# YOCO step with half-step FFNs, pooling mixer and sliding-window attention

A Trainium2 kernel in Tile, and a series of changes to it. Each change is traced through the code, then its result is given.

The kernel keeps 512 prompt tokens and 8 sample tokens as eight `x` tiles of 128 channels by 520 tokens, and runs four gated FFN calls, a windowed pooling mixer, a key/value projection, sliding-window attention with sinks and a final norm. Most large products split their operands into a high and a low float32r part and sum three matmuls per product in PSUM. `Weights` streams 256-column chunks by DMA into four `raw` slots and splits them into `wh` and `wl`, ahead of the matmuls that use them. ScalarE does copies, table functions and scaling, VectorE does the subtractions, masks, reductions and residual updates, and TensorE does matmuls and transposes into eight one-bank `ps` slots. Tile inserts the waits from the recorded reads and writes and gives a slot to a tile at its first write.

## The kernel

This version passes the check below.

~~~python
import math
from contextlib import ExitStack
import numpy as np
import concourse.bass as bass
import concourse.tile as tile
from concourse import mybir
from concourse.masks import make_identity
from concourse._compat import with_exitstack
F32 = mybir.dt.float32
F32R = mybir.dt.float32r
I32 = mybir.dt.int32
AF = mybir.ActivationFunctionType
ALU = mybir.AluOpType
AX = mybir.AxisListType
P = 128
D = 1024
KT = 8
FF = 2816
SP = 512
NS = 8
TOK = SP + NS
TW = TOK + NS
H = TOK // 2
PARTS = (8, 8, 6)
HD = 64
NB = SP // P
WINS = (2, 4, 8, 16)
EPS = 1e-5
PAST = 2048
NEG = -1.0e30
C_MASK = 0
C_COS = C_MASK + 512
C_SIN = C_COS + TOK
C_SEL = C_SIN + TOK
C_AB = C_SEL + 32
C_END = C_AB + 2
B_G = 0
B_S = 512
B_T = 520
B_W = 776
def shape_constants():
    c = np.zeros((P, C_END), np.float32)
    q = np.arange(P)[:, None]
    j = np.arange(256)[None, :]
    ok = (j > q) & (j <= q + P)
    c[:, C_MASK : C_MASK + 256] = np.where(ok & (j >= P), 0.0, NEG)
    c[:, C_MASK + 256 : C_MASK + 512] = np.where(ok, 0.0, NEG)
    pos = np.concatenate([np.arange(SP), np.full(NS, PAST)]).astype(np.float32)
    inv = np.power(500000.0, -np.arange(8) * (2.0 / 16)).astype(np.float32)
    ang = (inv[:, None] * pos[None, :]).astype(np.float32).astype(np.float64)
    cos, sin = np.cos(ang), np.sin(ang)
    c[:, C_COS : C_COS + TOK] = 1.0
    for h in (0, 64):
        c[h : h + 8, C_COS : C_COS + TOK] = cos
        c[h + 8 : h + 16, C_COS : C_COS + TOK] = cos
        c[h : h + 8, C_SIN : C_SIN + TOK] = -sin
        c[h + 8 : h + 16, C_SIN : C_SIN + TOK] = sin
    for gi, w in enumerate(WINS):
        for b in range(NS):
            for r in range(15 - (w - 1), 15):
                c[b * 15 + r, C_SEL + gi * NS + b] = 1.0
    c[:, C_AB] = 1.0
    c[120:, C_AB] = 0.0
    c[120:, C_AB + 1] = 1.0
    band = np.zeros((P, 4, B_W), np.float32)
    t = np.arange(P)[:, None]
    u = np.arange(256)[None, :]
    for gi, w in enumerate(WINS):
        win = (u >= t) & (u < t + w)
        band[:, gi, B_G + 128 : B_G + 384] = np.where(win, 1.0 / w, 0.0) - (u == t)
        cnt = np.minimum(w, u + 1).astype(np.float32)
        band[:, gi, B_T : B_T + 256] = np.where(win, 1.0 / cnt, 0.0) - (u == t)
        for b in range(NS):
            band[112 + b, gi, B_S + b] = 1.0 / w - 1.0
            band[120 + b, gi, B_S + b] = 1.0 / w
    return c, band
class Weights:
    def __init__(self, nc, rawp, splp, chunks_ahead, gran_ahead):
        self.nc, self.rawp, self.splp = nc, rawp, splp
        self.ca, self.ga = chunks_ahead, gran_ahead
        self.loads, self.grans = [], []
        self.nl = self.ns = self.ng = 0
        self.eng = 0
    def chunk(self, kt, dmas):
        self.loads.append([kt, dmas, None])
        return len(self.loads) - 1
    def granule(self, chunk, view):
        self.grans.append([chunk, view, None])
    def _load(self, i):
        while self.nl <= min(i, len(self.loads) - 1):
            kt, dmas, _ = self.loads[self.nl]
            raw = self.rawp.tile([P, KT, 256], F32, tag="raw", name=f"raw{self.nl}")
            for f in dmas:
                f(raw)
            self.loads[self.nl][2] = raw
            self.nl += 1
    def _split(self, i):
        nc = self.nc
        while self.ns <= min(i, len(self.grans) - 1):
            ch, view, _ = self.grans[self.ns]
            self._load(ch)
            kt, raw = self.loads[ch][0], self.loads[ch][2]
            src = view(raw)
            wh = self.splp.tile([P, KT, P], F32R, tag="wh", name=f"wh{self.ns}")
            wl = self.splp.tile([P, KT, P], F32R, tag="wl", name=f"wl{self.ns}")
            dh, dl = wh[:, :kt, :], wl[:, :kt, :]
            if len(src.shape) == 4:
                dh = dh.rearrange("p k (e d) -> p k e d", e=2)
                dl = dl.rearrange("p k (e d) -> p k e d", e=2)
            nc.scalar.activation(dh, src, AF.Copy)
            nc.vector.tensor_tensor(dl, src, dh.bitcast(F32), op=ALU.subtract)
            self.grans[self.ns][2] = (wh, wl)
            self._load(ch + self.ca)
            self.ns += 1
    def get(self):
        i = self.ng
        self._split(i)
        self.ng += 1
        return self.grans[i][2]
    def ahead(self):
        self._split(self.ng - 1 + self.ga)
@with_exitstack
def yoco_step(ctx, tc, ins, outs):
    nc = tc.nc
    (x_prompt, x_sample, state_pool, cache_k, cache_v, norm_g, w_gate, w_up, w_down, pool_w, pool_scale,
     kv_norm_g, w_kv, w_q, w_o, attn_sinks, final_norm_g, consts, bands) = ins
    y_prompt, y_sample, pool_prompt, pool_sample, k_win_p, v_win_p, k_win_s, v_win_s = outs
    V, S, T = nc.vector, nc.scalar, nc.tensor
    cp = ctx.enter_context(tc.tile_pool(name="cp", bufs=1))
    xp = ctx.enter_context(tc.tile_pool(name="xp", bufs=8))
    rawp = ctx.enter_context(tc.tile_pool(name="rawp", bufs=4))
    splp = ctx.enter_context(tc.tile_pool(name="splp", bufs=4))
    psp = ctx.enter_context(tc.tile_pool(name="psp", bufs=8, space=bass.MemoryType.PSUM))
    cnt = [0]
    def ps():
        cnt[0] += 1
        return psp.tile([P, 512], F32, tag="ps", name=f"ps{cnt[0]}")
    W = Weights(nc, rawp, splp, 2, 2)
    def plain(src3, kt, c):
        return W.chunk(kt, [lambda raw: nc.sync.dma_start(raw[:, :kt, :], src3[:, :, c * 256 : (c + 1) * 256])])
    def halves(ch, kt, n=2):
        return [(ch, lambda raw, j=j: raw[:, :kt, j * P : (j + 1) * P]) for j in range(n)]
    def plan_ffn(l, f):
        g3 = w_gate[l, f].rearrange("(k p) c -> p k c", p=P)
        u3 = w_up[l, f].rearrange("(k p) c -> p k c", p=P)
        d3 = w_down[l, f].rearrange("(k p) c -> p k c", p=P)
        t0 = 0
        for n in PARTS:
            for c in range(t0 // 2, (t0 + n) // 2):
                a = halves(plain(g3, KT, c), KT)
                b = halves(plain(u3, KT, c), KT)
                for g, u in zip(a, b):
                    W.granule(*g)
                    W.granule(*u)
            for c in range(4):
                for g in halves(plain(d3[:, t0 : t0 + n, :], n, c), n):
                    W.granule(*g)
            t0 += n
    plan_ffn(0, 0)
    plan_ffn(0, 1)
    kv3 = w_kv.rearrange("(k p) c -> p k c", p=P)
    for c in range(2):
        for g in halves(plain(kv3, KT, c), KT):
            W.granule(*g)
    plan_ffn(1, 0)
    wq5 = w_q[0].rearrange("(k p) (g e i d) -> p k g e i d", p=P, g=2, e=2, i=4)
    for t in range(0, 8, 2):
        gp, i = t // 4, t % 4
        def load_q(raw, gp=gp, i=i):
            r5 = raw.rearrange("p k (e i d) -> p k e i d", e=2, i=2)
            for e in range(2):
                nc.sync.dma_start(r5[:, :, e], wq5[:, :, gp, e, i : i + 2, :])
        ch = W.chunk(KT, [load_q])
        for j in range(2):
            W.granule(ch, lambda raw, j=j: raw.rearrange("p k (e i d) -> p k e i d", e=2, i=2)[:, :, :, j, :])
    wo5 = w_o[0].rearrange("(g e i d) c -> e d g i c", g=2, e=2, i=4)
    for c in range(4):
        def load_o(raw, c=c):
            for e in range(2):
                for g in range(2):
                    nc.sync.dma_start(
                        raw[e * 64 : (e + 1) * 64, g * 4 : g * 4 + 4, :],
                        wo5[e, :, g, :, c * 256 : (c + 1) * 256],
                    )
        for g in halves(W.chunk(KT, [load_o]), KT):
            W.granule(*g)
    plan_ffn(1, 1)
    ident = cp.tile([P, P], F32, name="ident")
    make_identity(nc, ident)
    ones = cp.tile([P, P], F32, name="ones")
    V.memset(ones, 1.0)
    acc = cp.tile([P, TW], F32, name="acc")
    V.memset(acc, 0.0)
    x = [cp.tile([P, TOK], F32, name=f"x{k}") for k in range(KT)]
    gT = cp.tile([P, 72], F32, name="gT")
    cst = cp.tile([P, C_END], F32, name="cst")
    sinks = cp.tile([P, 64], F32, name="sinks")
    nsinks = cp.tile([P, 64], F32, name="nsinks")
    sink_s = cp.tile([P, 2], F32, name="sink_s")
    with tc.tile_pool(name="ld", bufs=1) as ld:
        xs = ld.tile([NS, D], F32, name="xs")
        xt = ld.tile([P, NB, D], F32, name="xt")
        grow = ld.tile([72, P], F32, name="grow")
        xv = x_prompt[0].rearrange("(b p) c -> p b c", p=P)
        nc.scalar.dma_start(grow[0:48, :], norm_g.rearrange("l n (k p) -> (l n k) p", p=P))
        nc.scalar.dma_start(grow[48:56, :], kv_norm_g.rearrange("(k p) -> k p", p=P))
        nc.scalar.dma_start(grow[56:64, :], final_norm_g.rearrange("(k p) -> k p", p=P))
        nc.scalar.dma_start(grow[64:72, :], pool_scale.rearrange("l (k p) -> (l k) p", p=P))
        nc.scalar.dma_start(xs, x_sample[:, 0, :])
        for c in range(4):
            eng = nc.scalar if c % 2 else nc.sync
            eng.dma_start(xt[:, :, c * 256 : (c + 1) * 256], xv[:, :, c * 256 : (c + 1) * 256])
        W._load(2)
        nc.gpsimd.dma_start(cst, consts)
        nc.gpsimd.dma_start(
            sinks.rearrange("p (a b) -> p a b", a=4)[:, 0, :], attn_sinks.broadcast_to([P, 16])
        )
        for b in range(NS):
            nc.gpsimd.dma_start(sink_s[b * 16 : (b + 1) * 16, 0:1], attn_sinks.rearrange("l h -> h l"))
        nc.gpsimd.dma_start(pool_sample[0, :, 0:14, :], state_pool[0, :, 1:15, :])
        nc.gpsimd.dma_start(
            k_win_s[:, 0:127].rearrange("b s g d -> b s (g d)"), cache_k[:, 1:128].rearrange("b s g d -> b s (g d)")
        )
        nc.gpsimd.dma_start(
            v_win_s[:, 0:127].rearrange("b s g d -> b s (g d)"), cache_v[:, 1:128].rearrange("b s g d -> b s (g d)")
        )
        pg = ps()
        T.transpose(pg[:, :72], grow, ident[:72, :72])
        S.copy(gT, pg[:, :72])
        px = ps()
        for k in range(KT):
            T.transpose(px[:, k * NS : (k + 1) * NS], xs[:, k * P : (k + 1) * P], ident[:NS, :NS])
        for k in range(KT):
            V.tensor_copy(x[k][:, SP:TOK], px[:, k * NS : (k + 1) * NS])
        for k in range(KT):
            pk = ps()
            for b in range(NB):
                T.transpose(pk[:, b * P : (b + 1) * P], xt[:, b, k * P : (k + 1) * P], ident)
            V.tensor_copy(x[k][:, 0:SP], pk)
    def gcol(n, k):
        return gT[:, n * 8 + k : n * 8 + k + 1]
    N_KV, N_FIN, N_PS = 6, 7, 8
    r_tok = cp.tile([P, 8], F32, name="r_tok")
    R = cp.tile([P, TOK], F32, name="R")
    def square(k, tmp):
        tag, bufs = {"ff": ("g", 2), "pm": ("sq", 2), "at": ("rp0", 1)}[tmp.name[:2]]
        sq = tmp.tile([P, TOK], F32, tag=tag, name="sq", bufs=bufs)
        S.activation(sq, x[k], AF.Square)
        if k == 0:
            V.tensor_copy(acc[:, :TOK], sq)
        else:
            V.tensor_tensor(acc[:, :TOK], acc[:, :TOK], sq, op=ALU.add)
    def split_x(k, n):
        xh = xp.tile([P, TW], F32R, tag="xh", name="xh")
        xl = xp.tile([P, TW], F32R, tag="xl", name="xl")
        S.activation(xh[:, :TOK], x[k], AF.Copy, scale=gcol(n, k))
        V.scalar_tensor_tensor(
            xl[:, :TOK], x[k], gcol(n, k), xh[:, :TOK].bitcast(F32), op0=ALU.mult, op1=ALU.subtract
        )
        return xh, xl
    def rstd(broadcast=True):
        pss = ps()
        for t in range(5):
            lo = t * P if t < 4 else 400
            T.matmul(pss[:, t : t + 1], acc[:, lo : lo + P], ones[:, 0:1], start=True, stop=True)
        v = cp.tile([P, 5], F32, tag="nv", name="nv", bufs=2)
        y = cp.tile([P, 5], F32, tag="ny", name="ny", bufs=2)
        t1 = cp.tile([P, 5], F32, tag="nt", name="nt", bufs=2)
        V.tensor_scalar(v, pss[:, :5], 1.0 / D, EPS, op0=ALU.mult, op1=ALU.add)
        V.tensor_scalar(y.bitcast(I32), v.bitcast(I32), 1, None, op0=ALU.arith_shift_right)
        V.tensor_scalar(y.bitcast(I32), y.bitcast(I32), -1.0, float(0x5F3759DF), op0=ALU.mult, op1=ALU.add)
        for it in range(3):
            V.tensor_tensor(t1, y, y, op=ALU.mult)
            V.scalar_tensor_tensor(t1, t1, -0.5, v, op0=ALU.mult, op1=ALU.mult)
            o = r_tok[:, :5] if it == 2 else y
            V.scalar_tensor_tensor(o, t1, 1.5, y, op0=ALU.add, op1=ALU.mult)
        if broadcast:
            dg = cp.tile([P, 5, P], F32, tag="dg", name="dg")
            pr = ps()
            pr2 = ps()
            for t in range(4):
                V.tensor_scalar(dg[:, t, :], ident, r_tok[:, t : t + 1], None, op0=ALU.mult)
                T.matmul(pr[:, t * P : (t + 1) * P], ones, dg[:, t, :], start=True, stop=True)
            V.tensor_scalar(dg[:, 4, :NS], ident[:, 112:120], r_tok[:, 4:5], None, op0=ALU.mult)
            T.matmul(pr2[:, :NS], ones, dg[:, 4, :NS], start=True, stop=True)
            S.copy(R[:, :SP], pr)
            S.copy(R[:, SP:], pr2[:, :NS])
    def terms(w, xx):
        return ((w[0], xx[0]), (w[0], xx[1]), (w[1], xx[0]))
    def mm(jobs, mov, nk):
        for ks in (range(nk - 1), range(nk - 1, nk)):
            for w, banks in jobs:
                for k in ks:
                    for i, (a, b) in enumerate(terms(w, mov[k])):
                        for hf in range(2):
                            T.matmul(
                                banks[hf][:, :H],
                                a[:, k, :],
                                b[:, hf * H : (hf + 1) * H],
                                start=(k == 0 and i == 0),
                                stop=(k == nk - 1 and i == 2),
                            )
    def hcols(t, hf):
        return t[:, hf * H : (hf + 1) * H]
    def ffn(mov, do_rstd, after, tmp):
        t0 = 0
        for pi, n in enumerate(PARTS):
            hs = []
            for j in range(n):
                wg = W.get()
                pg = (ps(), ps())
                wu = W.get()
                pu = (ps(), ps())
                W.ahead()
                if pi == 0 and j == 0:
                    mm([(wg, pg), (wu, pu)], mov, KT)
                    do_rstd()
                else:
                    mm([(wg, pg)], mov, KT)
                    mm([(wu, pu)], mov, KT)
                g = tmp.tile([P, TOK], F32, tag="g", name="g")
                th = tmp.tile([P, TOK], F32, tag="th", name="th")
                u = tmp.tile([P, TOK], F32, tag="u", name="u")
                for hf in range(2):
                    V.tensor_tensor(hcols(g, hf), pg[hf][:, :H], hcols(R, hf), op=ALU.mult)
                S.activation(th, g, AF.Silu, scale=1.0)
                for hf in range(2):
                    V.tensor_tensor(hcols(u, hf), pu[hf][:, :H], hcols(R, hf), op=ALU.mult)
                V.tensor_tensor(u, th, u, op=ALU.mult)
                hh = tmp.tile([P, TOK], F32R, tag="hh", name="hh", bufs=8)
                hl = tmp.tile([P, TOK], F32R, tag="hl", name="hl", bufs=8)
                S.activation(hh, u, AF.Copy)
                V.tensor_tensor(hl, u, hh.bitcast(F32), op=ALU.subtract)
                hs.append((hh, hl))
            last = pi == len(PARTS) - 1
            for m0 in range(0, KT, 2):
                jobs = []
                for m in (m0, m0 + 1):
                    w = W.get()
                    jobs.append((w, (ps(), ps())))
                W.ahead()
                if m0 == 0:
                    mm(jobs, hs, n)
                for m, job in zip((m0, m0 + 1), jobs):
                    if m0:
                        mm([job], hs, n)
                    for hf in range(2):
                        V.scalar_tensor_tensor(
                            hcols(x[m], hf), job[1][hf][:, :H], 0.5, hcols(x[m], hf), op0=ALU.mult, op1=ALU.add
                        )
                    if last:
                        after(m, tmp)
            t0 += n
    def norm_after(n, lst):
        def f(k, tmp):
            lst.append(split_x(k, n))
            square(k, tmp)
        return f
    def ffn_pool():
        return tc.tile_pool(name="ff", bufs=2)
    mov0, mov1 = [], []
    with ffn_pool() as tmp:
        for k in range(KT):
            mov0.append(split_x(k, 0))
            square(k, tmp)
        ffn(mov0, rstd, norm_after(1, mov1), tmp)
    mov2 = []
    with tc.tile_pool(name="pm", bufs=2) as pm:
        wpr = rawp.tile([P, KT, 256], F32, tag="raw", name="wpr")
        nc.scalar.dma_start(wpr, pool_w[0].rearrange("g (k p) c -> p (g k) c", p=P))
        wph = pm.tile([P, KT, 256], F32R, name="wph", bufs=1)
        wpl = pm.tile([P, KT, 256], F32R, name="wpl", bufs=1)
        bdr = [rawp.tile([P, 2, B_W], F32, tag="raw", name=f"bdr{i}") for i in range(2)]
        bdh = pm.tile([P, 4, B_W], F32R, name="bdh", bufs=1)
        bdl = pm.tile([P, 4, 256], F32R, name="bdl", bufs=1)
        st = pm.tile([120, D], F32, name="st", bufs=1)
        for i in range(2):
            nc.scalar.dma_start(bdr[i], bands[:, 2 * i : 2 * i + 2, :])
        nc.scalar.dma_start(st, state_pool[0].rearrange("b r c -> (b r) c"))
        for a in range(2):
            sl = slice(a * 4, a * 4 + 4)
            S.activation(wph[:, sl, :], wpr[:, sl, :], AF.Copy)
            V.tensor_tensor(wpl[:, sl, :], wpr[:, sl, :], wph[:, sl, :].bitcast(F32), op=ALU.subtract)
        for gi in range(4):
            S.activation(bdh[:, gi, :], bdr[gi // 2][:, gi % 2, :], AF.Copy)
            V.tensor_tensor(
                bdl[:, gi, :],
                bdr[gi // 2][:, gi % 2, B_T : B_T + 256],
                bdh[:, gi, B_T : B_T + 256].bitcast(F32),
                op=ALU.subtract,
            )
        pst = ps()
        for k in range(KT):
            gi = k // 2
            T.matmul(
                pst[:, k * NS : (k + 1) * NS],
                st[:, k * P : (k + 1) * P],
                cst[:120, C_SEL + gi * NS : C_SEL + (gi + 1) * NS],
                start=True,
                stop=True,
            )
        sts = pm.tile([P, KT, NS], F32, name="sts", bufs=1)
        V.tensor_copy(sts, pst[:, : KT * NS].rearrange("p (k s) -> p k s", k=KT))
        for k in range(KT):
            xh, xl = mov1[k]
            V.tensor_copy(xh[:, TOK:TW], sts[:, k, :])
            V.tensor_tensor(xl[:, TOK:TW], sts[:, k, :], xh[:, TOK:TW].bitcast(F32), op=ALU.subtract)
        tok0 = (0, 128, 256, 384, 400)
        r5 = pm.tile([P, 1], F32, name="r5", bufs=1)
        def zt(gi):
            banks = [ps() for _ in range(3)]
            views = []
            for tau in range(5):
                o = banks[tau // 2][:, (tau % 2) * 256 : (tau % 2) * 256 + 256]
                views.append(o)
                n = 0
                for k in (2 * gi, 2 * gi + 1):
                    xh, xl = mov1[k]
                    s = slice(tok0[tau], tok0[tau] + P)
                    for a, b in ((xh, wph), (xh, wpl), (xl, wph)):
                        T.matmul(o, a[:, s], b[:, k, :], start=(n == 0), stop=(n == 5))
                        n += 1
            return views
        def zt_evac(views):
            zh = pm.tile([P, 5, 256], F32R, tag="zh", name="zh")
            zl = pm.tile([P, 5, 256], F32R, tag="zl", name="zl")
            for tau in range(5):
                rc = r_tok[:, tau : tau + 1] if tau < 4 else r5
                S.activation(zh[:, tau, :], views[tau], AF.Copy, scale=rc)
                V.scalar_tensor_tensor(
                    zl[:, tau, :], views[tau], rc, zh[:, tau, :].bitcast(F32), op0=ALU.mult, op1=ALU.subtract
                )
            return zh, zl
        def band(gi, zz):
            zh, zl = zz
            G = lambda c: bdh[:, gi, B_G + c : B_G + c + 256]
            t0h = bdh[:, gi, B_T : B_T + 256]
            for mi in range(2):
                m = 2 * gi + mi
                c = slice(mi * P, (mi + 1) * P)
                po = ps()
                pl = [(0, zh, t0h), (0, zl, t0h), (0, zh, bdl[:, gi, :]), (1, zh, G(0)), (1, zl, G(0))]
                pr = [(1, zh, G(256)), (1, zl, G(256)), (2, zh, G(128)), (2, zl, G(128)), (3, zh, G(0)), (3, zl, G(0))]
                for half, lst in ((0, pl), (1, pr)):
                    for i, (tau, z, b) in enumerate(lst):
                        T.matmul(
                            po[:, half * 256 : half * 256 + 256],
                            z[:, tau, c],
                            b,
                            start=(i == 0),
                            stop=(i == len(lst) - 1),
                        )
                pso = ps()
                bs = bdh[:, gi, B_S : B_S + NS]
                T.matmul(pso[:, :NS], zh[:, 4, c], bs, start=True, stop=False)
                T.matmul(pso[:, :NS], zl[:, 4, c], bs, start=False, stop=True)
                V.scalar_tensor_tensor(
                    x[m][:, SP:], pso[:, :NS], gcol(N_PS, m), x[m][:, SP:], op0=ALU.mult, op1=ALU.add
                )
                V.scalar_tensor_tensor(
                    x[m][:, :SP], po, gcol(N_PS, m), x[m][:, :SP], op0=ALU.mult, op1=ALU.add
                )
                mov2.append(split_x(m, 2))
                square(m, pm)
        hx = pm.tile([P, KT, P], F32, name="hx", bufs=1)
        for k in range(KT):
            S.activation(hx[:, k, 0:120], x[k][:, 400:520], AF.Copy, scale=gcol(1, k))
        z0 = zt(0)
        rstd(broadcast=False)
        z1 = zt(1)
        V.tensor_scalar(
            r5, r_tok[:, 4:5], cst[:, C_AB : C_AB + 1], cst[:, C_AB + 1 : C_AB + 2], op0=ALU.mult, op1=ALU.add
        )
        e0 = zt_evac(z0)
        e1 = zt_evac(z1)
        z2 = zt(2)
        band(0, e0)
        e2 = zt_evac(z2)
        z3 = zt(3)
        band(1, e1)
        e3 = zt_evac(z3)
        band(2, e2)
        band(3, e3)
        hrow = pm.tile([P, D], F32, name="hrow", bufs=1)
        for a in range(2):
            pt = ps()
            for k in range(4):
                T.transpose(pt[:120, k * P : (k + 1) * P], hx[:, a * 4 + k, 0:120], ident)
            S.activation(hrow[:120, a * 512 : (a + 1) * 512], pt[:120, :], AF.Copy, scale=r_tok[:120, 4:5])
        nc.gpsimd.dma_start(pool_prompt[0, 0], hrow[97:112, :])
        nc.gpsimd.dma_start(pool_sample[0, :, 14, :], hrow[112:120, :])
    movk, mov3 = [], []
    with ffn_pool() as tmp:
        ffn(mov2, rstd, norm_after(N_KV, movk), tmp)
    kvp = ctx.enter_context(tc.tile_pool(name="kvp", bufs=1))
    kTh = [kvp.tile([P, P + SP], F32R, name=f"kTh{g}") for g in range(2)]
    kTl = [kvp.tile([P, P + SP], F32R, name=f"kTl{g}") for g in range(2)]
    vh = kvp.tile([P, NB, 256], F32R, name="vh")
    vl = kvp.tile([P, NB, 256], F32R, name="vl")
    ktok = kvp.tile([NS, 256], F32, name="ktok")
    vtok = kvp.tile([NS, 256], F32, name="vtok")
    for g in range(2):
        V.memset(kTh[g][:, :P].bitcast(F32), 0.0)
        V.memset(kTl[g][:, :P].bitcast(F32), 0.0)
    swap = [i + 8 if i < 8 else i - 8 if i < 16 else i for i in range(32)]
    def rope(banks, cosr, sinr, pool):
        raw = pool.tile([P, TOK], F32, tag="rp0", name="rp0", bufs=1)
        sw = pool.tile([P, TOK], F32, tag="rp1", name="rp1", bufs=1)
        out = pool.tile([P, TOK], F32, tag="rp2", name="rp2", bufs=1)
        for hf in range(2):
            S.copy(hcols(raw, hf), banks[hf][:, :H])
            V.tensor_tensor(hcols(out, hf), banks[hf][:, :H], hcols(cosr, hf), op=ALU.mult)
        V.stream_shuffle(sw, raw, swap)
        V.tensor_tensor(sw, sw, sinr, op=ALU.mult)
        V.tensor_tensor(out, out, sw, op=ALU.add)
        return out
    with tc.tile_pool(name="kvt", bufs=1) as kvt:
        def kv_pass(after):
            ws = [W.get(), W.get()]
            W.ahead()
            banks = [(ps(), ps()) for _ in range(2)]
            for k in range(KT):
                for w, bk in zip(ws, banks):
                    for i, (a, b) in enumerate(terms(w, movk[k])):
                        for hf in range(2):
                            T.matmul(
                                bk[hf][:, :H],
                                a[:, k, :],
                                b[:, hf * H : (hf + 1) * H],
                                start=(k == 0 and i == 0),
                                stop=(k == KT - 1 and i == 2),
                            )
                after(k)
            return banks
        def kv_after_k(k):
            if k == 2:
                rstd()
        kb = kv_pass(kv_after_k)
        vb = kv_pass(lambda k: mov3.append(split_x(k, 3)))
        cosr = kvt.tile([P, TOK], F32, name="cosr")
        sinr = kvt.tile([P, TOK], F32, name="sinr")
        V.tensor_tensor(cosr, cst[:, C_COS : C_COS + TOK], R, op=ALU.mult)
        V.tensor_tensor(sinr, cst[:, C_SIN : C_SIN + TOK], R, op=ALU.mult)
        win = kvt.tile([P, 256], F32, name="win")
        pk = ps()
        for g in range(2):
            kT = rope(kb[g], cosr, sinr, kvt)
            S.activation(kTh[g][:, P:], kT[:, :SP], AF.Copy)
            V.tensor_tensor(kTl[g][:, P:], kT[:, :SP], kTh[g][:, P:].bitcast(F32), op=ALU.subtract)
            T.transpose(pk[:, g * P : (g + 1) * P], kT[:, 384:512], ident)
            T.transpose(pk[:NS, 256 + g * P : 256 + (g + 1) * P], kT[:, SP:], ident)
        S.copy(win, pk[:, :256])
        S.copy(ktok, pk[:NS, 256:512])
        nc.gpsimd.dma_start(k_win_p[0].rearrange("s g d -> s (g d)"), win)
        nc.gpsimd.dma_start(k_win_s[:, 127].rearrange("b g d -> b (g d)"), ktok)
        win2 = kvt.tile([P, 256], F32, name="win2")
        vT = [kvt.tile([P, TOK], F32, tag=f"vT{g}", name="vT") for g in range(2)]
        for g in range(2):
            for hf in range(2):
                V.tensor_tensor(hcols(vT[g], hf), vb[g][hf][:, :H], hcols(R, hf), op=ALU.mult)
        for b2 in range(2):
            pv = ps()
            for b in (2 * b2, 2 * b2 + 1):
                for g in range(2):
                    o = (b % 2) * 256 + g * P
                    T.transpose(pv[:, o : o + P], vT[g][:, b * P : (b + 1) * P], ident)
            pv3 = pv.rearrange("p (b c) -> p b c", b=2)
            o3 = slice(2 * b2, 2 * b2 + 2)
            S.activation(vh[:, o3, :], pv3, AF.Copy)
            V.tensor_tensor(vl[:, o3, :], pv3, vh[:, o3, :].bitcast(F32), op=ALU.subtract)
            if b2 == 1:
                V.tensor_copy(win2, pv[:, 256:512])
        nc.gpsimd.dma_start(v_win_p[0].rearrange("s g d -> s (g d)"), win2)
        pvs = ps()
        for g in range(2):
            T.transpose(pvs[:NS, g * P : (g + 1) * P], vT[g][:, SP:], ident)
        S.copy(vtok, pvs[:NS, :256])
        nc.gpsimd.dma_start(v_win_s[:, 127].rearrange("b g d -> b (g d)"), vtok)
    mov4 = []
    with ffn_pool() as tmp:
        ffn(mov3, lambda: None, norm_after(4, mov4), tmp)
    mov5, mov6 = [], []
    with tc.tile_pool(name="at", bufs=2) as at:
        s4 = sinks.rearrange("p (g i b e) -> p g i b e", g=2, i=4, b=4)
        sraw = at.tile([P, 16], F32, name="sraw", bufs=1)
        V.tensor_copy(sraw, sinks[:, 0:16])
        sr = sraw.rearrange("p (g e i) -> p g i e", g=2, e=2)
        for b in range(4):
            for g in range(2):
                V.tensor_copy(s4[:, g, :, b, :], sr[:, g])
        V.tensor_scalar(nsinks, sinks, -1.0, None, op0=ALU.mult)
        V.tensor_scalar(sink_s[:, 1:2], sink_s[:, 0:1], -1.0, None, op0=ALU.mult)
        cosq = at.tile([P, TOK], F32, name="cosq", bufs=1)
        sinq = at.tile([P, TOK], F32, name="sinq", bufs=1)
        qs = at.tile([P, KT, NS], F32, name="qs", bufs=1)
        oT = [at.tile([P, TOK], F32, name=f"oT{t}", bufs=1) for t in range(KT)]
        def window(b, cache, new, tag):
            w = at.tile([P, 256], F32, tag=tag, name=tag, bufs=2)
            nc.gpsimd.dma_start(w[0:127, :], cache[b, 1:128].rearrange("s g d -> s (g d)"))
            nc.gpsimd.dma_start(w[127:128, :], new[b : b + 1, :])
            return w
        def q_mm(t):
            w = W.get()
            banks = (ps(), ps())
            W.ahead()
            mm([(w, banks)], mov4, KT)
            return banks
        def q_evac(t, banks):
            qT = rope(banks, cosq, sinq, at)
            qh = at.tile([P, SP], F32R, tag="qh", name="qh")
            ql = at.tile([P, SP], F32R, tag="ql", name="ql")
            S.activation(qh, qT[:, :SP], AF.Copy)
            V.tensor_tensor(ql, qT[:, :SP], qh.bitcast(F32), op=ALU.subtract)
            V.tensor_copy(qs[:, t, :], qT[:, SP:])
            return qh, ql
        def scores(t, qq, bs):
            gp = t // 4
            qh, ql = qq
            mx = at.tile([P, 4], F32, tag="mx", name="mx")
            nm = at.tile([P, 4], F32, tag="nm", name="nm")
            es = at.tile([P, 4], F32, tag="es", name="es")
            den = at.tile([P, 4], F32, tag="den", name="den")
            sms = []
            c0 = t * 8 + bs[0] * 2
            pe = (ps(), ps())
            for bi, b in enumerate(bs):
                for e in range(2):
                    rows = slice(e * 64, e * 64 + 64)
                    o = pe[e][:, bi * 256 : (bi + 1) * 256]
                    qc = slice(b * P, (b + 1) * P)
                    kc_ = slice(b * P, b * P + 256)
                    T.matmul(o, qh[rows, qc], kTh[gp][rows, kc_], start=True, stop=False)
                    T.matmul(o, ql[rows, qc], kTh[gp][rows, kc_], start=False, stop=False)
                    T.matmul(o, qh[rows, qc], kTl[gp][rows, kc_], start=False, stop=True)
            for bi, b in enumerate(bs):
                sm = at.tile([P, 512], F32, tag="sm", name="sm", bufs=4)
                mk = C_MASK if b == 0 else C_MASK + 256
                for e in range(2):
                    V.tensor_tensor_reduce(
                        out=sm[:, e * 256 : (e + 1) * 256],
                        in0=pe[e][:, bi * 256 : (bi + 1) * 256],
                        in1=cst[:, mk : mk + 256],
                        op0=ALU.add,
                        op1=ALU.max,
                        scale=1.0,
                        scalar=NEG,
                        accum_out=mx[:, bi * 2 + e : bi * 2 + e + 1],
                    )
                sms.append(sm)
            V.scalar_tensor_tensor(nm, mx, -1.0, nsinks[:, c0 : c0 + 4], op0=ALU.mult, op1=ALU.min)
            V.tensor_tensor(es, sinks[:, c0 : c0 + 4], nm, op=ALU.add)
            S.activation(es, es, AF.Exp)
            for i in range(4):
                sl = sms[i // 2][:, (i % 2) * 256 : (i % 2) * 256 + 256]
                S.activation(sl, sl, AF.Exp, bias=nm[:, i : i + 1], accum_out=den[:, i : i + 1])
            V.tensor_tensor(den, den, es, op=ALU.add)
            V.reciprocal(den, den)
            for i in range(4):
                sl = sms[i // 2][:, (i % 2) * 256 : (i % 2) * 256 + 256]
                V.tensor_scalar(sl, sl, den[:, i : i + 1], None, op0=ALU.mult)
            return sms
        def attend(t, bs, sms):
            gp = t // 4
            po = ps()
            for bi, b in enumerate(bs):
                kts = (1,) if b == 0 else (0, 1)
                pt = ps()
                for kt in kts:
                    for e in range(2):
                        T.transpose(
                            pt[:, kt * 256 + e * P : kt * 256 + (e + 1) * P],
                            sms[bi][:, e * 256 + kt * P : e * 256 + (kt + 1) * P],
                            ident,
                        )
                c = slice(kts[0] * 256, 512)
                pth = at.tile([P, 512], F32R, tag="pth", name="pth")
                ptl = at.tile([P, 512], F32R, tag="ptl", name="ptl")
                S.activation(pth[:, c], pt[:, c], AF.Copy)
                V.tensor_tensor(ptl[:, c], pt[:, c], pth[:, c].bitcast(F32), op=ALU.subtract)
                n = 0
                for kt in kts:
                    kb_ = b - 1 + kt
                    kc_ = slice(kt * 256, kt * 256 + 256)
                    vs = slice(gp * P, (gp + 1) * P)
                    for a, p_ in ((vh, pth), (vl, pth), (vh, ptl)):
                        T.matmul(
                            po[:, bi * 256 : (bi + 1) * 256],
                            a[:, kb_, vs],
                            p_[:, kc_],
                            start=(n == 0),
                            stop=(n == 3 * len(kts) - 1),
                        )
                        n += 1
            po3 = po.rearrange("p (b e q) -> p b e q", b=2, e=2)
            for e in range(2):
                rows = slice(e * 64, e * 64 + 64)
                dst = oT[t][rows, bs[0] * P : (bs[1] + 1) * P].rearrange("p (b q) -> p b q", b=2)
                S.copy(dst, po3[rows, :, e, :])
        pend = None
        b0 = q_mm(0)
        rstd()
        V.scalar_tensor_tensor(cosq, cst[:, C_COS : C_COS + TOK], 0.125, R, op0=ALU.mult, op1=ALU.mult)
        V.scalar_tensor_tensor(sinq, cst[:, C_SIN : C_SIN + TOK], 0.125, R, op0=ALU.mult, op1=ALU.mult)
        qcur = q_evac(0, b0)
        for t in range(KT):
            if t + 1 < KT:
                nb = q_mm(t + 1)
            sA = scores(t, qcur, (0, 1))
            if pend is not None:
                attend(t - 1, (2, 3), pend)
            if t + 1 < KT:
                qnext = q_evac(t + 1, nb)
            pend = scores(t, qcur, (2, 3))
            attend(t, (0, 1), sA)
            if t + 1 < KT:
                qcur = qnext
        pS = (ps(), ps())
        for b in range(NS):
            pk = ps()
            kc = window(b, cache_k, ktok, "kc")
            for g in range(2):
                T.transpose(pk[:, g * P : (g + 1) * P], kc[:, g * P : (g + 1) * P], ident)
            kTs = at.tile([P, 256], F32, tag="kTs", name="kTs")
            V.tensor_copy(kTs, pk[:, :256])
            for g in range(2):
                for e in range(2):
                    rows = slice(e * 64, e * 64 + 64)
                    c0 = b * 8 + g * 4
                    T.matmul(
                        pS[e][:, c0 : c0 + 4],
                        kTs[rows, g * P : (g + 1) * P],
                        qs[rows, g * 4 : g * 4 + 4, b],
                        start=True,
                        stop=True,
                    )
        sT = at.tile([P, P], F32, tag="sT", name="sT")
        for e in range(2):
            V.tensor_copy(
                sT.rearrange("p (a e i) -> p a e i", e=2, i=4)[:, :, e, :],
                pS[e][:, :64].rearrange("p (a i) -> p a i", i=4),
            )
        attend(KT - 1, (2, 3), pend)
        pS2 = ps()
        T.transpose(pS2[:, :P], sT, ident)
        smx = at.tile([P, 4], F32, name="smx", bufs=1)
        pr = at.tile([P, P], F32, name="pr", bufs=1)
        V.tensor_reduce(smx[:, 0:1], pS2[:, :P], axis=AX.X, op=ALU.max)
        V.scalar_tensor_tensor(smx[:, 1:2], smx[:, 0:1], -1.0, sink_s[:, 1:2], op0=ALU.mult, op1=ALU.min)
        S.activation(pr, pS2[:, :P], AF.Exp, bias=smx[:, 1:2], accum_out=smx[:, 2:3])
        S.activation(smx[:, 3:4], sink_s[:, 0:1], AF.Exp, bias=smx[:, 1:2])
        V.tensor_tensor(smx[:, 2:3], smx[:, 2:3], smx[:, 3:4], op=ALU.add)
        V.reciprocal(smx[:, 2:3], smx[:, 2:3])
        V.tensor_scalar(pr, pr, smx[:, 2:3], None, op0=ALU.mult)
        pS3 = ps()
        T.transpose(pS3[:, :P], pr, ident)
        prT = at.tile([P, P], F32, name="prT", bufs=1)
        V.tensor_copy(prT, pS3[:, :P])
        pO = ps()
        for b in range(NS):
            vc = window(b, cache_v, vtok, "vc")
            for g in range(2):
                c0 = b * 16 + g * 8
                T.matmul(
                    pO[:, c0 : c0 + 8], vc[:, g * P : (g + 1) * P], prT[:, c0 : c0 + 8], start=True, stop=True
                )
        pO5 = pO[:, :P].rearrange("p (b t e i) -> p t e i b", b=NS, t=2, e=2)
        for t in range(KT):
            for e in range(2):
                rows = slice(e * 64, e * 64 + 64)
                V.tensor_copy(oT[t][rows, SP:], pO5[rows, t // 4, e, t % 4, :])
        for t in range(KT):
            oh = xp.tile([P, TW], F32R, tag="xh", name="oh")
            ol = xp.tile([P, TW], F32R, tag="xl", name="ol")
            S.activation(oh[:, :TOK], oT[t], AF.Copy)
            V.tensor_tensor(ol[:, :TOK], oT[t], oh[:, :TOK].bitcast(F32), op=ALU.subtract)
            mov5.append((oh, ol))
        for m in range(KT):
            w = W.get()
            banks = (ps(), ps())
            W.ahead()
            mm([(w, banks)], mov5, KT)
            for hf in range(2):
                V.tensor_tensor(hcols(x[m], hf), banks[hf][:, :H], hcols(x[m], hf), op=ALU.add)
            square(m, at)
    for m in range(KT):
        mov6.append(split_x(m, 5))
    fin = ctx.enter_context(tc.tile_pool(name="fin", bufs=1))
    xg = []
    with ffn_pool() as tmp:
        def final_after(k, tmp):
            square(k, tmp)
        ffn(mov6, rstd, final_after, tmp)
    with tc.tile_pool(name="yo", bufs=1) as yo:
        xg = [yo.tile([P, TOK], F32, name=f"xg{k}") for k in range(KT)]
        for k in range(KT):
            S.activation(xg[k], x[k], AF.Copy, scale=gcol(N_FIN, k))
        rstd(broadcast=False)
        for t in range(5):
            lo, n = (t * P, P) if t < 4 else (400, 120)
            yt = yo.tile([P, D], F32, tag="yt", name="yt", bufs=3)
            for a in range(2):
                pt = ps()
                for k in range(4):
                    T.transpose(pt[:n, k * P : (k + 1) * P], xg[a * 4 + k][:, lo : lo + n], ident)
                if a:
                    S.activation(yt[:n, 512:], pt[:n, :], AF.Copy, scale=r_tok[:n, t : t + 1])
                else:
                    V.tensor_scalar(yt[:n, :512], pt[:n, :], r_tok[:n, t : t + 1], None, op0=ALU.mult)
            if t < 4:
                (nc.sync if t % 2 else nc.scalar).dma_start(y_prompt[0, t * P : (t + 1) * P, :], yt)
            else:
                nc.sync.dma_start(y_sample[:, 0, :], yt[112:120, :])
_INS = ['x_prompt', 'x_sample', 'state_pool', 'cache_k_win', 'cache_v_win', 'norm_g', 'ffn_w_gate', 'ffn_w_up',
        'ffn_w_down', 'pool_w', 'pool_scale', 'kv_norm_g', 'w_kv', 'w_q', 'w_o', 'attn_sinks', 'final_norm_g']
_OUTS = [((1, 512, 1024), 'float32'), ((8, 1, 1024), 'float32'), ((1, 1, 15, 1024), 'float32'),
         ((1, 8, 15, 1024), 'float32'), ((1, 128, 4, 64), 'float32'), ((1, 128, 4, 64), 'float32'),
         ((8, 128, 4, 64), 'float32'), ((8, 128, 4, 64), 'float32')]
def kernel(**inputs):
    import concourse.bacc as _bacc
    import concourse.tile as _tile
    from concourse.bass_utils import run_bass_kernel_spmd as _run
    nc = _bacc.Bacc("TRN2", target_bir_lowering=False, num_devices=1)
    arrays, args = {}, []
    c, band = shape_constants()
    given = {name: np.ascontiguousarray(inputs[name]) for name in _INS}
    given["consts"], given["bands"] = c, band
    for name, a in given.items():
        arrays[f"in_{name}_dram"] = a
        args.append(nc.dram_tensor(f"in_{name}_dram", a.shape, mybir.dt.from_np(a.dtype), kind="ExternalInput").ap())
    outs = []
    for i, (shape, dtype) in enumerate(_OUTS):
        dt = mybir.dt.from_np(np.dtype(dtype))
        outs.append(nc.dram_tensor(f"out_{i}_dram", shape, dt, kind="ExternalOutput").ap())
    with _tile.TileContext(nc) as tc:
        yoco_step(tc, args, outs)
    r = _run(nc, [arrays], core_ids=[0])
    return tuple(r.results[0][f"out_{i}_dram"] for i in range(len(_OUTS)))
~~~

## The check

Each version is built for the chip and then run in the instruction-level simulator with its race detector on. The run must end, and the outputs must be finite and agree with the reference within bounds. A version can fail by a data race (a PSUM bank conflict among them), a semaphore race, a deadlock, NaN or inf, wrong values, a read of memory that it has not written, or a refusal by the build. The simulator fills memory that was never written with NaN and refuses most reads of bytes that still belong to an earlier tile. Tile gives a tile its slot at its first write; tiles of one tag take their slots in the order in which the code first writes them, while other ready work may be reordered; a deadlock over slots is found when the kernel is built.

## Change 1, to the kernel above

~~~diff
--- before.py
+++ after.py
@@ -346,7 +346,7 @@
                         mm([job], hs, n)
                     for hf in range(2):
                         V.scalar_tensor_tensor(
-                            hcols(x[m], hf), job[1][hf][:, :H], 0.5, hcols(x[m], hf), op0=ALU.mult, op1=ALU.add
+                            hcols(x[m], hf), job[1][hf][:, :H], 0.25, hcols(x[m], hf), op0=ALU.mult, op1=ALU.add
                         )
                     if last:
                         after(m, tmp)
~~~

The factor that multiplies each down-projection result before it is added to `x[m]` in `ffn` goes from 0.5 to 0.25, while the activation that forms `u` stays `AF.Silu`. Two things are to be checked: whether the product in `u`, as split into `hh` and `hl`, carries the factor of two that 0.25 presumes, and whether the `x` that all `ffn` calls leave yields outputs within the bounds.

`V.tensor_tensor(hcols(g, hf), pg[hf][:, :H], hcols(R, hf), op=ALU.mult)` leaves the normalised gate in `g`, and `S.activation(th, g, AF.Silu, scale=1.0)` writes g·sigmoid(g) to `th`. `V.tensor_tensor(u, th, u, op=ALU.mult)` multiplies this by the up projection. `hh` is a copy of `u` and `hl` is `u` minus `hh`, so the pair sums to `u` with factor one. The down weights are split into `wh` and `wl` with no scale either. No factor of two reaches `job[1][hf]`.

The update therefore adds 0.25 of the down projection, where the kernel above adds 0.5 of the same quantity. `ffn` is called four times, so `x` loses half of four contributions. The first loss is already in `hx`, which feeds `pool_prompt` and `pool_sample`; all of them reach the final `x[k]` behind `y_prompt` and `y_sample`.

`rstd` supplies one number per token. Since x + 0.25d is not a multiple of x + 0.5d, normalising does not bring the direction back, and `y_prompt` and `y_sample` leave the bounds.

Verdict: it gives wrong values.

Result: the version gave wrong values.

~~~text
output 0 (1, 512, 1024): relative error 2.302e-01 (under 2e-2 is asked for); farthest at (0, 465, 247): 1.3934277296066284 for 0.20739567279815674
output 1 (8, 1, 1024): relative error 2.226e-01 (under 2e-2 is asked for); farthest at (4, 0, 784): 0.8099690675735474 for 1.772369146347046
output 2 (1, 1, 15, 1024): relative error 1.440e-01 (under 2e-2 is asked for); farthest at (0, 0, 5, 528): -1.0955687761306763 for -0.4777870774269104
output 3 (1, 8, 15, 1024): relative error 3.609e-02 (under 2e-2 is asked for); farthest at (0, 4, 14, 110): 0.15588045120239258 for 0.6940805912017822
output 4 (1, 128, 4, 64): relative error 1.808e-01 (under 2e-2 is asked for); farthest at (0, 33, 0, 56): 1.4795690774917603 for 0.7321627736091614
[cut]
~~~

## Change 2, to the kernel above

~~~diff
--- before.py
+++ after.py
@@ -323,10 +323,11 @@
                 u = tmp.tile([P, TOK], F32, tag="u", name="u")
                 for hf in range(2):
                     V.tensor_tensor(hcols(g, hf), pg[hf][:, :H], hcols(R, hf), op=ALU.mult)
-                S.activation(th, g, AF.Silu, scale=1.0)
+                S.activation(th, g, AF.Tanh, scale=0.5)
                 for hf in range(2):
                     V.tensor_tensor(hcols(u, hf), pu[hf][:, :H], hcols(R, hf), op=ALU.mult)
-                V.tensor_tensor(u, th, u, op=ALU.mult)
+                V.scalar_tensor_tensor(g, th, 1.0, g, op0=ALU.add, op1=ALU.mult)
+                V.tensor_tensor(u, g, u, op=ALU.mult)
                 hh = tmp.tile([P, TOK], F32R, tag="hh", name="hh", bufs=8)
                 hl = tmp.tile([P, TOK], F32R, tag="hl", name="hl", bufs=8)
                 S.activation(hh, u, AF.Copy)
~~~

The gate's `AF.Silu` is replaced by `AF.Tanh` of half the gate, with `(th + 1) * g` written back into `g` and multiplied into `u`; the residual factor stays 0.5. Two things are to be checked: whether the scale of the new `u` matches the 0.5 applied at the update of `x[m]`, and whether `g` still holds the gate when the in-place product reads it.

`S.activation(th, g, AF.Tanh, scale=0.5)` gives tanh(g/2), which equals 2·sigmoid(g) − 1. `V.scalar_tensor_tensor(g, th, 1.0, g, op0=ALU.add, op1=ALU.mult)` forms (th + 1)·g, which is 2·g·sigmoid(g), twice the SiLU of the gate. `V.tensor_tensor(u, g, u, op=ALU.mult)` carries this two into `u`, and `hh` and `hl` sum to `u` without scaling. The update of `x[m]` still multiplies by 0.5, so each call adds 1.0 of the down projection, where the kernel above adds 0.5.

The two `hcols(g, hf)` products write `g`, the activation reads it, and the in-place product reads `th`, so it waits until the activation has finished reading `g`. Its input and output name the same elements in the same order, and each element is read before its own result replaces it. `g` still holds the gate there, and the factor is exactly two.

All four `ffn` calls double their contribution to `x`. The per-token `rstd` cannot turn x + d into x + 0.5d, so wrong values reach the outputs.

Verdict: it gives wrong values.

Result: the version gave wrong values.

~~~text
output 0 (1, 512, 1024): relative error 3.933e-01 (under 2e-2 is asked for); farthest at (0, 46, 961): -1.3855102062225342 for 0.551827073097229
output 1 (8, 1, 1024): relative error 3.809e-01 (under 2e-2 is asked for); farthest at (4, 0, 784): 3.461313247680664 for 1.772369146347046
output 2 (1, 1, 15, 1024): relative error 2.503e-01 (under 2e-2 is asked for); farthest at (0, 0, 7, 621): 0.8915611505508423 for 2.0399177074432373
output 3 (1, 8, 15, 1024): relative error 6.293e-02 (under 2e-2 is asked for); farthest at (0, 4, 14, 469): 1.218254566192627 for 0.3189173638820648
output 4 (1, 128, 4, 64): relative error 3.199e-01 (under 2e-2 is asked for); farthest at (0, 61, 1, 1): -0.4167458117008209 for -1.8933653831481934
[cut]
~~~

## Change 3, to the kernel above

~~~diff
--- before.py
+++ after.py
@@ -504,9 +504,9 @@
         V.memset(kTl[g][:, :P].bitcast(F32), 0.0)
     swap = [i + 8 if i < 8 else i - 8 if i < 16 else i for i in range(32)]
     def rope(banks, cosr, sinr, pool):
-        raw = pool.tile([P, TOK], F32, tag="rp0", name="rp0", bufs=1)
-        sw = pool.tile([P, TOK], F32, tag="rp1", name="rp1", bufs=1)
-        out = pool.tile([P, TOK], F32, tag="rp2", name="rp2", bufs=1)
+        raw = pool.tile([P, TOK], F32, tag="rp0", name="rp0")
+        sw = pool.tile([P, TOK], F32, tag="rp1", name="rp1")
+        out = pool.tile([P, TOK], F32, tag="rp2", name="rp2")
         for hf in range(2):
             S.copy(hcols(raw, hf), banks[hf][:, :H])
             V.tensor_tensor(hcols(out, hf), banks[hf][:, :H], hcols(cosr, hf), op=ALU.mult)
~~~

The three tiles of `rope` drop `bufs=1` and take the default of the pool passed in, one for `kvt` and two for `at`. Two things are to be checked: whether SBUF has room for second slots of `rp0`, `rp1` and `rp2` in `at` beside all open pools, and whether tag `rp0` stays consistent with `square`, which asks for it in `at` with `bufs=1`.

In the kernel above `at` needs 60,416 B per partition, of which the three `rope` tags take 3 × 2,080 B. Second slots add 6,240 B and make 66,656 B. The other open pools take 31,840 B (`cp`), 33,792 (`xp`), 32,768 (`rawp`), 32,768 (`splp`) and 20,480 (`kvp`), together 151,648 B. Of about 208 KiB usable, about 61,200 B remain. The second slots do not fit, which is one fault.

`q_evac` calls `rope(banks, cosq, sinq, at)`, which asks for tag `rp0` without `bufs` and so registers it with the default of `at`, two. After the output projection `square(m, at)` looks up `"at": ("rp0", 1)` and calls `tmp.tile([P, TOK], F32, tag=tag, name="sq", bufs=bufs)` with `bufs` equal to 1. One tag shares one set of slots, so it cannot have both counts.

The conflict is met at that `tile` call, while the code of the `at` block is still being traced. The size of `at` is complete only after its last tile has been asked for, so the tag stops the build first.

Verdict: the build refuses it.

Result: the version was refused by the build.

~~~text
AssertionError: In a pool, same tags must have the same bufs, align_bytes and offset, but bufs 1 != 2 or align_bytes 32 != 32 or offset None != None for rp0
  line 835, in kernel: yoco_step(tc, args, outs)
  line 784, in yoco_step: square(m, at)
  line 247, in square: sq = tmp.tile([P, TOK], F32, tag=tag, name="sq", bufs=bufs)
~~~

## Change 4, to the kernel above

~~~diff
--- before.py
+++ after.py
@@ -323,10 +323,11 @@
                 u = tmp.tile([P, TOK], F32, tag="u", name="u")
                 for hf in range(2):
                     V.tensor_tensor(hcols(g, hf), pg[hf][:, :H], hcols(R, hf), op=ALU.mult)
-                S.activation(th, g, AF.Silu, scale=1.0)
+                S.activation(th, g, AF.Tanh, scale=0.5)
                 for hf in range(2):
                     V.tensor_tensor(hcols(u, hf), pu[hf][:, :H], hcols(R, hf), op=ALU.mult)
-                V.tensor_tensor(u, th, u, op=ALU.mult)
+                V.scalar_tensor_tensor(g, th, 1.0, g, op0=ALU.add, op1=ALU.mult)
+                V.tensor_tensor(u, g, u, op=ALU.mult)
                 hh = tmp.tile([P, TOK], F32R, tag="hh", name="hh", bufs=8)
                 hl = tmp.tile([P, TOK], F32R, tag="hl", name="hl", bufs=8)
                 S.activation(hh, u, AF.Copy)
@@ -346,7 +347,7 @@
                         mm([job], hs, n)
                     for hf in range(2):
                         V.scalar_tensor_tensor(
-                            hcols(x[m], hf), job[1][hf][:, :H], 0.5, hcols(x[m], hf), op0=ALU.mult, op1=ALU.add
+                            hcols(x[m], hf), job[1][hf][:, :H], 0.25, hcols(x[m], hf), op0=ALU.mult, op1=ALU.add
                         )
                     if last:
                         after(m, tmp)
@@ -632,7 +633,6 @@
                     T.matmul(o, qh[rows, qc], kTh[gp][rows, kc_], start=True, stop=False)
                     T.matmul(o, ql[rows, qc], kTh[gp][rows, kc_], start=False, stop=False)
                     T.matmul(o, qh[rows, qc], kTl[gp][rows, kc_], start=False, stop=True)
-            for bi, b in enumerate(bs):
                 sm = at.tile([P, 512], F32, tag="sm", name="sm", bufs=4)
                 mk = C_MASK if b == 0 else C_MASK + 256
                 for e in range(2):
~~~

The gate is computed through `AF.Tanh` with a residual factor of 0.25, and `scores` merges its two loops so each block's mask-and-max follows its own matmuls. Two things are to be checked: whether the second block's `start=True` matmuls into `pe[e]` leave the first block's columns intact and apart from their reads, and whether 0.25 matches the scale of `(th + 1) * g` in `u`.

For `bi` 0 the matmuls fill columns 0:256 of `pe[0]` and `pe[1]`, and for `bi` 1 columns 256:512 of the same two banks. The Trainium skill, page "PSUM — Partial Sum Buffer", states that a first matmul clears the written-bits of its whole bank but leaves the data. The first block's group has already ended with `start=False, stop=True`, and no later matmul of this call accumulates onto columns 0:256, so the cleared bits change nothing.

The reductions of block 0 read the bank that the matmuls of block 1 write. Tile serialises accesses of two engines to one bank of a tile, so block 1 waits for those reads. They wait for matmuls and for an `mx` and an `sm` slot; the last reader of the earlier `mx` and the `attend` that reads the earlier `sm` are both written before this call. No circle forms.

`th` holds tanh(g/2), so (th + 1)·g is 2·g·sigmoid(g). `u` and its split `hh`, `hl` carry this two into the down projection, and 0.25 × 2 = 0.5, the half-step that the kernel above adds to `x[m]`.

Verdict: it passes the check.

Result: the version passed the check.

## Change 5, on top of change 4

~~~diff
--- before.py
+++ after.py
@@ -243,8 +243,7 @@
     r_tok = cp.tile([P, 8], F32, name="r_tok")
     R = cp.tile([P, TOK], F32, name="R")
     def square(k, tmp):
-        tag, bufs = {"ff": ("g", 2), "pm": ("sq", 2), "at": ("rp0", 1)}[tmp.name[:2]]
-        sq = tmp.tile([P, TOK], F32, tag=tag, name="sq", bufs=bufs)
+        sq = tmp.tile([P, TOK], F32, tag="sq", name="sq")
         S.activation(sq, x[k], AF.Square)
         if k == 0:
             V.tensor_copy(acc[:, :TOK], sq)
@@ -505,9 +504,9 @@
         V.memset(kTl[g][:, :P].bitcast(F32), 0.0)
     swap = [i + 8 if i < 8 else i - 8 if i < 16 else i for i in range(32)]
     def rope(banks, cosr, sinr, pool):
-        raw = pool.tile([P, TOK], F32, tag="rp0", name="rp0", bufs=1)
-        sw = pool.tile([P, TOK], F32, tag="rp1", name="rp1", bufs=1)
-        out = pool.tile([P, TOK], F32, tag="rp2", name="rp2", bufs=1)
+        raw = pool.tile([P, TOK], F32, tag="rp0", name="rp0")
+        sw = pool.tile([P, TOK], F32, tag="rp1", name="rp1")
+        out = pool.tile([P, TOK], F32, tag="rp2", name="rp2")
         for hf in range(2):
             S.copy(hcols(raw, hf), banks[hf][:, :H])
             V.tensor_tensor(hcols(out, hf), banks[hf][:, :H], hcols(cosr, hf), op=ALU.mult)
@@ -595,11 +594,16 @@
         sinq = at.tile([P, TOK], F32, name="sinq", bufs=1)
         qs = at.tile([P, KT, NS], F32, name="qs", bufs=1)
         oT = [at.tile([P, TOK], F32, name=f"oT{t}", bufs=1) for t in range(KT)]
-        def window(b, cache, new, tag):
-            w = at.tile([P, 256], F32, tag=tag, name=tag, bufs=2)
-            nc.gpsimd.dma_start(w[0:127, :], cache[b, 1:128].rearrange("s g d -> s (g d)"))
-            nc.gpsimd.dma_start(w[127:128, :], new[b : b + 1, :])
-            return w
+        kc, vc = [], []
+        for b in range(NS):
+            kcb = at.tile([P, 256], F32, tag="kc", name="kc", bufs=8)
+            vcb = at.tile([P, 256], F32, tag="vc", name="vc", bufs=8)
+            nc.gpsimd.dma_start(kcb[0:127, :], cache_k[b, 1:128].rearrange("s g d -> s (g d)"))
+            nc.gpsimd.dma_start(vcb[0:127, :], cache_v[b, 1:128].rearrange("s g d -> s (g d)"))
+            nc.gpsimd.dma_start(kcb[127:128, :], ktok[b : b + 1, :])
+            nc.gpsimd.dma_start(vcb[127:128, :], vtok[b : b + 1, :])
+            kc.append(kcb)
+            vc.append(vcb)
         def q_mm(t):
             w = W.get()
             banks = (ps(), ps())
@@ -623,11 +627,11 @@
             den = at.tile([P, 4], F32, tag="den", name="den")
             sms = []
             c0 = t * 8 + bs[0] * 2
-            pe = (ps(), ps())
             for bi, b in enumerate(bs):
+                psc = ps()
                 for e in range(2):
                     rows = slice(e * 64, e * 64 + 64)
-                    o = pe[e][:, bi * 256 : (bi + 1) * 256]
+                    o = psc[:, e * 256 : (e + 1) * 256]
                     qc = slice(b * P, (b + 1) * P)
                     kc_ = slice(b * P, b * P + 256)
                     T.matmul(o, qh[rows, qc], kTh[gp][rows, kc_], start=True, stop=False)
@@ -638,7 +642,7 @@
                 for e in range(2):
                     V.tensor_tensor_reduce(
                         out=sm[:, e * 256 : (e + 1) * 256],
-                        in0=pe[e][:, bi * 256 : (bi + 1) * 256],
+                        in0=psc[:, e * 256 : (e + 1) * 256],
                         in1=cst[:, mk : mk + 256],
                         op0=ALU.add,
                         op1=ALU.max,
@@ -707,39 +711,36 @@
                 nb = q_mm(t + 1)
             sA = scores(t, qcur, (0, 1))
             if pend is not None:
-                attend(t - 1, (2, 3), pend)
+                attend(t - 1, (0, 1), pend[0])
             if t + 1 < KT:
                 qnext = q_evac(t + 1, nb)
-            pend = scores(t, qcur, (2, 3))
-            attend(t, (0, 1), sA)
+            sB = scores(t, qcur, (2, 3))
+            if pend is not None:
+                attend(t - 1, (2, 3), pend[1])
+            pend = (sA, sB)
             if t + 1 < KT:
                 qcur = qnext
-        pS = (ps(), ps())
+        pS = ps()
         for b in range(NS):
             pk = ps()
-            kc = window(b, cache_k, ktok, "kc")
             for g in range(2):
-                T.transpose(pk[:, g * P : (g + 1) * P], kc[:, g * P : (g + 1) * P], ident)
+                T.transpose(pk[:, g * P : (g + 1) * P], kc[b][:, g * P : (g + 1) * P], ident)
             kTs = at.tile([P, 256], F32, tag="kTs", name="kTs")
             V.tensor_copy(kTs, pk[:, :256])
             for g in range(2):
                 for e in range(2):
                     rows = slice(e * 64, e * 64 + 64)
-                    c0 = b * 8 + g * 4
+                    c0 = b * 16 + g * 8 + e * 4
                     T.matmul(
-                        pS[e][:, c0 : c0 + 4],
+                        pS[:, c0 : c0 + 4],
                         kTs[rows, g * P : (g + 1) * P],
                         qs[rows, g * 4 : g * 4 + 4, b],
                         start=True,
                         stop=True,
                     )
         sT = at.tile([P, P], F32, tag="sT", name="sT")
-        for e in range(2):
-            V.tensor_copy(
-                sT.rearrange("p (a e i) -> p a e i", e=2, i=4)[:, :, e, :],
-                pS[e][:, :64].rearrange("p (a i) -> p a i", i=4),
-            )
-        attend(KT - 1, (2, 3), pend)
+        V.tensor_copy(sT, pS[:, :P])
+        attend(KT - 1, (0, 1), pend[0])
         pS2 = ps()
         T.transpose(pS2[:, :P], sT, ident)
         smx = at.tile([P, 4], F32, name="smx", bufs=1)
@@ -751,17 +752,17 @@
         V.tensor_tensor(smx[:, 2:3], smx[:, 2:3], smx[:, 3:4], op=ALU.add)
         V.reciprocal(smx[:, 2:3], smx[:, 2:3])
         V.tensor_scalar(pr, pr, smx[:, 2:3], None, op0=ALU.mult)
+        attend(KT - 1, (2, 3), pend[1])
         pS3 = ps()
         T.transpose(pS3[:, :P], pr, ident)
         prT = at.tile([P, P], F32, name="prT", bufs=1)
         V.tensor_copy(prT, pS3[:, :P])
         pO = ps()
         for b in range(NS):
-            vc = window(b, cache_v, vtok, "vc")
             for g in range(2):
                 c0 = b * 16 + g * 8
                 T.matmul(
-                    pO[:, c0 : c0 + 8], vc[:, g * P : (g + 1) * P], prT[:, c0 : c0 + 8], start=True, stop=True
+                    pO[:, c0 : c0 + 8], vc[b][:, g * P : (g + 1) * P], prT[:, c0 : c0 + 8], start=True, stop=True
                 )
         pO5 = pO[:, :P].rearrange("p (b t e i) -> p t e i b", b=NS, t=2, e=2)
         for t in range(KT):
~~~

`square` and `rope` take default slot counts, all cache windows are loaded up front, scores share one bank per block, and `pend` carries two score sets. Two things are to be checked: whether SBUF holds eight `kc`, eight `vc` and the added `sq` and `rope` slots in `at` beside the open pools, and whether four `sm` slots suffice while `pend` holds `sA` and `sB` into the next `scores`.

In the version it starts from, `at` needs 60,416 B per partition. `sq` becomes a tag of its own with two slots of 2,080 B, which adds 4,160. Second slots of `rp0`, `rp1` and `rp2` add 6,240. `kc` and `vc` go from two to eight slots of 1,024 B each, which adds 2 × 6,144 = 12,288. The sum is 83,104 B. `cp`, `xp`, `rawp`, `splp` and `kvp` are open and take 31,840 + 33,792 + 32,768 + 32,768 + 20,480 = 151,648 B. Of about 212,800 B usable, about 61,200 B remain, so `at` is over by more than 21,000 B.

For `sm`, `pend` holds four tiles when the next `scores` first writes a fifth. What releases `sA` is the set of transposes in `attend(t - 1, (0, 1), pend[0])`. They need no new `sm` tile, and two query banks, two `psc`, one `po` and two `pt` make seven of eight `ps` slots. That ready work can go ahead of the waiting reduction.

The space for `at` decides, and the build refuses the pool.

Verdict: the build refuses it.

Result: the version was refused by the build.

~~~text
ValueError: Not enough space for pool "at" with 81.15625 kb per partition, max_allocated=0 in MemoryType.SB. There was 59.75 kb per partition left
  Pool allocated at kernel.py:583
  line 836, in kernel: yoco_step(tc, args, outs)
~~~

## Change 6, to the kernel above

~~~diff
--- before.py
+++ after.py
@@ -243,8 +243,7 @@
     r_tok = cp.tile([P, 8], F32, name="r_tok")
     R = cp.tile([P, TOK], F32, name="R")
     def square(k, tmp):
-        tag, bufs = {"ff": ("g", 2), "pm": ("sq", 2), "at": ("rp0", 1)}[tmp.name[:2]]
-        sq = tmp.tile([P, TOK], F32, tag=tag, name="sq", bufs=bufs)
+        sq = tmp.tile([P, TOK], F32, tag="sq", name="sq")
         S.activation(sq, x[k], AF.Square)
         if k == 0:
             V.tensor_copy(acc[:, :TOK], sq)
~~~

`square` stops borrowing tags `g` and `rp0` and allocates its tile under tag `sq` with the default slot count of whichever pool it is given. Two things are to be checked: whether SBUF has room for two `sq` slots in `at` beside its other tiles and all open pools, and whether the `ff` pool also fits with two `sq` slots added to `g`, `th`, `u`, `hh` and `hl`.

`at` holds `oT` at 8 × 2,080 = 16,640 B per partition, `cosq` and `sinq` at 4,160, the three `rope` tags at 6,240, `qh` and `ql` at 8,192, `sm` at 8,192, `pth` and `ptl` at 8,192, `kc` and `vc` at 4,096, `kTs` at 2,048, `sT`, `pr` and `prT` at 2,048, and small tiles at 608. That is 60,416 B. `square` had used the slot of `rp0`, which `rope` still needs; two `sq` slots add 4,160 and give 64,576 B.

The open pools `cp`, `xp`, `rawp`, `splp` and `kvp` take 31,840 + 33,792 + 32,768 + 32,768 + 20,480 = 151,648 B. The Trainium skill, page "SBUF — State Buffer", gives about 208 KiB usable, 212,992 B, so no more than 61,344 B remain. `at` exceeds this by 3,232 B.

The `ff` pool needs 3 × 2 × 2,080 for `g`, `th` and `u`, 16 × 2,080 for `hh` and `hl`, and 4,160 for `sq`, together 49,920 B. This fits even with `kvp` open. `at` alone does not fit, and the build refuses it.

Verdict: the build refuses it.

Result: the version was refused by the build.

~~~text
ValueError: Not enough space for pool "at" with 63.0625 kb per partition, max_allocated=0 in MemoryType.SB. There was 59.75 kb per partition left
  Pool allocated at kernel.py:582
  line 834, in kernel: yoco_step(tc, args, outs)
~~~

## Change 7, to the kernel above

~~~diff
--- before.py
+++ after.py
@@ -632,7 +632,6 @@
                     T.matmul(o, qh[rows, qc], kTh[gp][rows, kc_], start=True, stop=False)
                     T.matmul(o, ql[rows, qc], kTh[gp][rows, kc_], start=False, stop=False)
                     T.matmul(o, qh[rows, qc], kTl[gp][rows, kc_], start=False, stop=True)
-            for bi, b in enumerate(bs):
                 sm = at.tile([P, 512], F32, tag="sm", name="sm", bufs=4)
                 mk = C_MASK if b == 0 else C_MASK + 256
                 for e in range(2):
~~~

`scores` merges its two loops over `bs`, so each block's mask-and-max on `pe` follows that block's matmuls instead of waiting for both blocks. Two things are to be checked: whether the second block's `start=True` matmuls leave the first block's finished columns of `pe[e]` unchanged, and whether those matmuls and the vector reads of the same bank are kept from overlapping.

Each `ps` tile is one 2 KiB bank, 512 fp32 columns. Block `bi` 0 writes columns 0:256 of `pe[0]` and `pe[1]`, block `bi` 1 columns 256:512. A `start=True` matmul clears the written-bits of the whole bank and overwrites data only in its own columns. By then the three matmuls of block 0 on that bank have been issued, the last with `stop=True`, and matmuls complete in program order. Nothing accumulates onto columns 0:256 again in this call, so their sums stand.

`V.tensor_tensor_reduce` for block 0 reads `pe[e][:, bi * 256 : (bi + 1) * 256]` while the next matmuls aim at the same bank. On the chip such a pair would collide, although the columns differ. Tile serialises accesses of two engines to one bank of a tile, so the matmuls of block 1 wait for both reads of block 0.

Those reads need an `sm` slot. With four slots, each `scores` call from `t` 1 on reuses the two slots that the same half of the previous `t` held, and the `attend` that reads those is written before the call. The wait therefore ends, and `mx` still gets column `bi * 2 + e`.

Verdict: it passes the check.

Result: the version passed the check.

## Change 8, on top of change 4

~~~diff
--- before.py
+++ after.py
@@ -243,8 +243,7 @@
     r_tok = cp.tile([P, 8], F32, name="r_tok")
     R = cp.tile([P, TOK], F32, name="R")
     def square(k, tmp):
-        tag, bufs = {"ff": ("g", 2), "pm": ("sq", 2), "at": ("rp0", 1)}[tmp.name[:2]]
-        sq = tmp.tile([P, TOK], F32, tag=tag, name="sq", bufs=bufs)
+        sq = tmp.tile([P, TOK], F32, tag="g" if tmp.name.startswith("ff") else "sq", name="sq", bufs=2)
         S.activation(sq, x[k], AF.Square)
         if k == 0:
             V.tensor_copy(acc[:, :TOK], sq)
@@ -623,11 +622,11 @@
             den = at.tile([P, 4], F32, tag="den", name="den")
             sms = []
             c0 = t * 8 + bs[0] * 2
-            pe = (ps(), ps())
             for bi, b in enumerate(bs):
+                psc = ps()
                 for e in range(2):
                     rows = slice(e * 64, e * 64 + 64)
-                    o = pe[e][:, bi * 256 : (bi + 1) * 256]
+                    o = psc[:, e * 256 : (e + 1) * 256]
                     qc = slice(b * P, (b + 1) * P)
                     kc_ = slice(b * P, b * P + 256)
                     T.matmul(o, qh[rows, qc], kTh[gp][rows, kc_], start=True, stop=False)
@@ -638,7 +637,7 @@
                 for e in range(2):
                     V.tensor_tensor_reduce(
                         out=sm[:, e * 256 : (e + 1) * 256],
-                        in0=pe[e][:, bi * 256 : (bi + 1) * 256],
+                        in0=psc[:, e * 256 : (e + 1) * 256],
                         in1=cst[:, mk : mk + 256],
                         op0=ALU.add,
                         op1=ALU.max,
@@ -714,7 +713,7 @@
             attend(t, (0, 1), sA)
             if t + 1 < KT:
                 qcur = qnext
-        pS = (ps(), ps())
+        pS = ps()
         for b in range(NS):
             pk = ps()
             kc = window(b, cache_k, ktok, "kc")
@@ -725,20 +724,16 @@
             for g in range(2):
                 for e in range(2):
                     rows = slice(e * 64, e * 64 + 64)
-                    c0 = b * 8 + g * 4
+                    c0 = b * 16 + g * 8 + e * 4
                     T.matmul(
-                        pS[e][:, c0 : c0 + 4],
+                        pS[:, c0 : c0 + 4],
                         kTs[rows, g * P : (g + 1) * P],
                         qs[rows, g * 4 : g * 4 + 4, b],
                         start=True,
                         stop=True,
                     )
         sT = at.tile([P, P], F32, tag="sT", name="sT")
-        for e in range(2):
-            V.tensor_copy(
-                sT.rearrange("p (a e i) -> p a e i", e=2, i=4)[:, :, e, :],
-                pS[e][:, :64].rearrange("p (a i) -> p a i", i=4),
-            )
+        V.tensor_copy(sT, pS[:, :P])
         attend(KT - 1, (2, 3), pend)
         pS2 = ps()
         T.transpose(pS2[:, :P], sT, ident)
~~~

`square` uses a two-slot `sq` tag outside the `ff` pools, and the score matmuls of both `e` halves go into one bank, `psc` per block and a single `pS`. Two things are to be checked: whether SBUF has room for both `sq` slots in `at` beside `rp0` and the open pools, and whether matmuls from the two row halves may write one bank of `psc` or `pS`.

In the version it starts from, `at` needs 60,416 B per partition, and `square` there shares the one slot of `rp0`. Now `tmp.name` is `at`, so the tag is `"sq"` with `bufs=2`, and `rp0` stays for `rope`. Two slots of 520 fp32 add 2 × 2,080 = 4,160 B, which makes 64,576 B. The open pools `cp`, `xp`, `rawp`, `splp` and `kvp` take 31,840 + 33,792 + 32,768 + 32,768 + 20,480 = 151,648 B of about 212,800 B usable. About 61,200 B remain, about 3,400 B too few. The `psc` and `pS` tiles lie in PSUM and give no SBUF back.

In `psc` the matmuls with `rows` 0:64 and 64:128 write columns 0:256 and 256:512 of one bank. The Trainium skill, page "PSUM — Partial Sum Buffer", states that different row tiles must not access one bank at the same time, so the two halves have to be kept apart in time. This concerns matmuls that run.

The size of `at` is settled while the kernel is built, before any matmul, and the build refuses the pool.

Verdict: the build refuses it.

Result: the version was refused by the build.

~~~text
ValueError: Not enough space for pool "at" with 63.0625 kb per partition, max_allocated=0 in MemoryType.SB. There was 59.75 kb per partition left
  Pool allocated at kernel.py:583
  line 830, in kernel: yoco_step(tc, args, outs)
~~~
